# A change to a kernel

A Trainium2 kernel in raw Bass. Each change is traced through the code before it is run; then its result is given, and at the end why.

## The inputs

From the reference program:

~~~python
D_MODEL = 2048
BATCH = 1
SEQ = 256
DEPTH = 2
N_HEADS_MLA = 8
QK_NOPE_DIM = 128
QK_ROPE_DIM = 64
V_HEAD_DIM = 128
Q_LORA_RANK = 512
KV_LORA_RANK = 256
D_MLA = N_HEADS_MLA * V_HEAD_DIM
ROPE_THETA = 10000.0
Q_BLOCK = 128
POOL_WINDOWS = (2, 4, 8, 16)
N_POOL_GROUPS = 4
POOL_GROUP_DIM = 128
D_POOL = N_POOL_GROUPS * POOL_GROUP_DIM
N_CONV_HEADS = 4
CONV_HEAD_DIM = 128
D_CONV = N_CONV_HEADS * CONV_HEAD_DIM
CONV_WIDTH = 3
D_MIX = D_MLA + D_POOL + D_CONV
SPLIT_SIZES = (Q_LORA_RANK, KV_LORA_RANK, QK_ROPE_DIM, D_MLA, D_POOL, D_POOL, D_CONV, D_CONV, D_CONV, D_CONV)
D_IN_PROJ = sum(SPLIT_SIZES)
LN_EPS = 1e-5
RMS_EPS = 1e-6
DEEPNORM_ALPHA = (2 * DEPTH) ** 0.25
DEEPNORM_BETA = (8 * DEPTH) ** -0.25
DEPTH_2 = 1
HEAD_DIM = D_MODEL // 16
FOX_HEADS = 6
SWA_HEADS = 6
SWA_KV_HEADS = 2
MEM_HEADS = 4
MEM_LEN = 256
WINDOW = 128
D_FF = 5632
EPS = 1e-6
NEG_INF = -1e30
FOX_W = FOX_HEADS * HEAD_DIM
SWA_Q_W = SWA_HEADS * HEAD_DIM
MEM_W = MEM_HEADS * HEAD_DIM
def setup_inputs(seed=0):
    out = dict(first_inputs(seed))
    for name, value in second_inputs(seed + 1).items():
        if name != "x":
            out[name + "_2"] = value
    return out
def setup_inputs(seed=0):
    import zlib
    import numpy as np
    out = dict(_drawn_inputs(seed))
    spreads = {}
    factors = {'emb_ln_g': 4.604,
     'emb_ln_b': 4.037,
     'q_norm_g': 8.0,
     'kv_norm_g': 8.0,
     'pool_scale': 3.94,
     'b_out': 18.048,
     'ln_g': 3.582,
     'ln_b': 2.944,
     'ffn1_norm_2': 6.46,
     'mix_norm_2': 6.278,
     'mem_norm_2': 8.0,
     'fox_q_gain_2': 8.0,
     'fox_k_gain_2': 8.0,
     'swa_q_gain_2': 8.0,
     'swa_k_gain_2': 8.0,
     'swa_sinks_2': 31.352,
     'mem_q_gain_2': 8.0,
     'mem_k_gain_2': 8.0,
     'ffn2_norm_2': 7.394}
    for name, (base, spread) in spreads.items():
        noise = np.random.default_rng([zlib.crc32(name.encode()), seed]).standard_normal(out[name].shape)
        drawn = base * np.exp(spread * noise) if base else spread * noise
        out[name] = __import__('jax').numpy.asarray(drawn.astype(out[name].dtype))
    for name, factor in factors.items():
        out[name] = (out[name] * factor).astype(out[name].dtype)
    return out
~~~

## The kernel

This version passes the check below. Parts that the changes do not touch are left out, as marked.

~~~python
from contextlib import ExitStack
import numpy as np
import concourse.bass as bass
from concourse import mybir
F32 = mybir.dt.float32
F32R = mybir.dt.float32r
I32 = mybir.dt.int32
ALU = mybir.AluOpType
ACT = mybir.ActivationFunctionType
AX = mybir.AxisListType
P = 128
D = 2048
S = 256
KT = D // P
TB = S // P
# ... lines 16 to 19 left out
KQ, KKV = QLAT // P, KVLAT // P
GROUPS = 4
WINDOWS = (2, 4, 8, 16)
FOX, SWA, SWA_KV, MEM = 6, 6, 2, 4
# ... lines 24 to 28 left out
HALF = CT // 2
LN_EPS, RMS_EPS = 1e-5, 1e-6
# ... lines 31 to 56 left out
        self.name, self.n, self.pieces, self.tiles, self.groups = name, slabs, pieces, tiles, groups
# ... lines 58 to 60 left out
    for layer in range(DEPTH):
# ... lines 62 to 77 left out
        r.s0, r.t0, r.g0 = s, t, g
        s, t, g = s + r.n, t + r.tiles, g + r.n * r.groups
        r.kind = next((k for n, k in (("up", "tile"), ("down", "down"), ("uq", "uq"), ("uk", "uk"), ("uv", "uv"),
                                      ("pool", "pool"), ("mem_v", "natural"), ("nat", "natural"))
                       if r.name.startswith(n)), "tile")
        r.layer = int(r.name[-1]) if r.name[-1].isdigit() else 0
# ... lines 84 to 99 left out
REGIONS = plan()
REG = {r.name: r for r in REGIONS}
# ... lines 102 to 111 left out
    at = r.g0 + (s - r.s0) * r.groups
# ... lines 113 to 117 left out
LAYER_NORMS = ("emb", "ln0", "ln1")
SHIFT_TILES = 4
CUTS = ((0, 1), (1, 4), (4, 8), (8, 12), (12, 16))
FILLS = {"mem": "gv", "emb": "gg", "ln0": "gg", "ln1": "vv", "mix": "gv", "ffn2": "vv"}
NORMED_T = {}
_n = 0
for _name in NORMS:
    NORMED_T[_name] = _n
    _n += {"mem": KT, "mix": KT}.get(_name, len(CUTS) if _name in LAYER_NORMS else 0)
def high_count(name, kt):
    return KT * list(FILLS).index(name) + kt + 1
def low_count(name, kt):
    who, n = FILLS[name][kt % 2], 0
    for other, engines in FILLS.items():
        for k in range(KT if other != name else kt + 1):
# ... lines 133 to 144 stand in the diff
    put(slot + 2, "turn", n)
    put(last, "mixv", n)
MLA_ALL = DEPTH * HEADS
# ... lines 148 to 150 left out
def layer_steps(layer):
    steps = {}
    def put(slot, *step):
        for name, first in (("in_a", 0), ("uq", 16), ("uk", 20), ("uv", 21), ("in_b", 23), ("pool", 31),
                            ("in_c", 32), ("out", 48)):
# ... lines 156 to 183 stand in the diff
    def put(slot, *step):
        where = (("nat0", slot) if slot < 4 else ("heads", slot - 4) if slot < 28 else ("nat1", slot - 28)
                 if slot < 32 else ("after", slot - 32))
        steps.setdefault(where, []).append(step)
    put(1, "forget")
# ... lines 189 to 197 left out
def ffn_steps():
    steps = {}
# ... lines 200 to 215 left out
def build(nc, t):
    with ExitStack() as ctx:
        cursor = [(nc.sbuf_base + 31) // 32 * 32]
        def at(name, shape, dt, offset=None):
            size = int(np.prod(shape[1:])) * 4
            if offset is None:
                offset = cursor[0]
                cursor[0] += (size + 31) // 32 * 32
            return nc.alloc_sbuf_tensor_at(name, shape, dt, offset=offset)
# ... lines 225 to 231 left out
        work = cursor[0]
        cursor[0] += 63488
        KB = 1024
        memx = at("memx", [P, KT, S], F32, work)
# ... lines 236 to 243 stand in the diff
        hidden = at("hidden", [P, CT, 2 * S], F32R, work)
        lat = at("lat", [P, 8, S], F32, work)
        v_mla = at("v_mla", [P, TB, HEADS * P], F32, work)
        lats = at("lats", [P, KQ + KKV, 2 * S], F32R, work + 8 * KB)
        pooled = at("pooled", [P, GROUPS, 2 * S], F32R, work + 8 * KB)
        rope_t = at("rope_t", [P, 4, TB, S], F32, work + 8 * KB)
        branch = at("branch", [P, 4, S], F32, work + 32 * KB)
# ... lines 251 to 255 left out
        mix = at("mix", [P, KT, S], F32, work + 46 * KB)
# ... lines 257 to 261 left out
        gate = at("gate", [P, S], F32)
# ... lines 263 to 267 left out
        scale_a = at("scale_a", [P, 2 * S], F32)
        scale_b = at("scale_b", [P, 2 * S], F32)
        mean = at("mean", [P, S], F32)
        dummy = at("dummy", [P, 1], F32)
        cos = at("cos", [P, S], F32)
        sin = at("sin", [P, S], F32)
# ... lines 274 to 276 left out
        wfh = at("wfh", [P, KT, FOX], F32R)
        wfl = at("wfl", [P, KT, FOX], F32R)
        fz = at("fz", [P, 4, TB, FOX], F32)
# ... lines 280 to 287 stand in the diff
        acc = [bank(f"acc{i}", [P, 2 * S]) for i in range(2)]
        score = [bank(f"score{i}", [P, TB, S]) for i in range(2)]
        turn_ps = bank("turn_ps", [P, TB, S])
        head_ps = [bank(f"head_ps{i}", [P, 2 * S]) for i in range(2)]
        sums = bank("sums", [P, 2 * S])
        def sem(name):
            return ctx.enter_context(nc.semaphore(name))
        loaded = [sem(f"loaded{i}") for i in range(RAW)]
        highs = sem("highs")
        lows_a = sem("lows_a")
        lows_b = sem("lows_b")
        products = sem("products")
        low_ready = sem("low_ready")
        stored = sem("stored")
        dve_order, act_order = sem("dve_order"), sem("act_order")
# ... lines 303 to 314 stand in the diff
        lat_sq_done, lat_sums, lat_var, lat_root, lat_ready = (
            sem(n) for n in ("lat_sq_done", "lat_sums", "lat_var", "lat_root", "lat_ready"))
        roped = sem("roped")
        gate_exp, gated = sem("gate_exp"), sem("gated")
        pool_ready = sem("pool_ready")
        negmax = sem("negmax")
        scores_done, shifted, exps, probs, turns, turned_s, mixed, head_out = (
            sem(n) for n in ("scores_done", "shifted", "exps", "probs", "turns", "turned_s", "mixed", "head_out"))
        sink_exp = sem("sink_exp")
        pair_sq, pair_sum, pair_var, pair_ln, pair_exp, pair_done = (
            sem(n) for n in ("pair_sq", "pair_sum", "pair_var", "pair_ln", "pair_exp", "pair_done"))
        logit_rows = sem("logit_rows")
        wf_split, logits, logit_in, soft_exp, soft_ln, logf, cum_sum, cum_done, decay_sum, decay_done = (
            sem(n) for n in ("wf_split", "logits", "logit_in", "soft_exp", "soft_ln", "logf", "cum_sum", "cum_done",
                             "decay_sum", "decay_done"))
        mix_final, mix_h, mix_l = sem("mix_final"), sem("mix_h"), sem("mix_l")
        def p_(name, i=0, n=1):
            o, w = AT[name]
            assert i + n <= w
            return par[:, o + i:o + i + n]
        ident = p_("ident", 0, P)
        ones = p_("ones", 0, P)
# ... lines 337 to 339 left out
        def walk(eng, slot, between, chain=None):
# ... lines 341 to 377 left out
        def steps_at(r, k, i):
            return STEPS.get((r.name, k), []) if i is None else []
# ... lines 380 to 468 left out
        def _(eng):
# ... lines 470 to 472 left out
            for n in range(1, 4):
                eng.dma_start(memx[:, 4 * n:4 * n + 4, :], t["mem"][:, 4 * n:4 * n + 4, :]).then_inc(mem_in[n], 16)
            eng.dma_start(pos[:, :], t["positions"]).then_inc(pos_in, 16)
            def slot(r, k, i):
# ... lines 477 to 482 left out
                if r.name == "mem_k" and k == 1:
                    eng.dma_start(x[:, :, :], t["x"]).then_inc(x_in, 16)
                if r.name == "mem_k" and k == 3:
                    eng.dma_start(par[:, cut:NPAR], t["par"][:, cut:NPAR]).then_inc(masks_in, 16)
# ... lines 487 to 495 stand in the diff
            def product(bank_, hi, lo, moving, start, stop):
                eng.matmul(bank_[:, :], hi, moving, start=start, stop=False)
                return eng.matmul(bank_[:, S:2 * S], lo, moving[:, 0:S], start=False, stop=stop)
            def product_natural(bank_, still, hi, lo, b, start, stop):
                xh, xl = still[:, b * P:(b + 1) * P], still[:, S + b * P:S + (b + 1) * P]
                eng.matmul(bank_[:, :], xh, hi, start=start, stop=False)
                eng.matmul(bank_[:, :], xl, hi, start=False, stop=False)
                return eng.matmul(bank_[:, :], xh, lo, start=False, stop=stop)
            def sum_over_features(out, tiles):
                for n, a in enumerate(tiles):
# ... lines 506 to 513 stand in the diff
                    eng.wait_ge((lows_a, lows_b)[piece], val(s + 1, 4, i))
                def bank_free(tile, per):
                    if r.t0 + tile >= 2:
                        eng.wait_ge(stored, val(r.t0 + tile - 1, per, i))
                    return acc[(r.t0 + tile) % 2]
                def hl(b):
                    b += (8 - r.pieces[0]) * (b >= r.pieces[0])
                    return high[:, pos_, b * P:(b + 1) * P], low[:, pos_, b * P:(b + 1) * P]
# ... lines 522 to 527 stand in the diff
                            n = mix_split(r.name)
                            eng.wait_ge(mix_l, 4 * n + MIX_ORDER[n].index(b // 4) + 1)
                        if k == 0 and norms_before(r.name):
                            wait_split(eng, norms_before(r.name)[0], b)
                        last = product(a, *hl(b), in_mix(r)[:, b, :], b == 0, b == KT - 1)
                        if b % 8 == 7:
                            last.then_inc(products, 1)
                elif r.kind == "down":
# ... lines 536 to 538 left out
                    for b in range(HALF):
                        if b in (0, r.pieces[0]):
                            piece_ready(int(b > 0))
                        last = product(a, *hl(b), hidden[:, HALF * half + b, :], half == 0 and b == 0,
# ... lines 543 to 545 left out
                elif r.kind in ("uq", "uk"):
                    eng.wait_ge(lat_ready, r.layer + 1)
                    per, src = (KQ, 0) if r.kind == "uq" else (KKV, KQ)
                    for m in range(r.groups):
                        a = bank_free(k * r.groups + m, 0)
                        for b in range(per):
                            if m * per + b in (0, r.pieces[0]):
                                piece_ready(int(m * per + b > 0))
                            last = product(a, *hl(m * per + b), lats[:, src + b, :], b == 0, b == per - 1)
                        last.then_inc(products, 1)
                elif r.kind == "pool":
                    piece_ready(0)
                    piece_ready(1)
                    for g in range(GROUPS):
                        a = bank_free(g, 0)
                        eng.wait_ge(pool_ready, GROUPS * r.layer + g + 1)
                        product(a, *hl(g), pooled[:, g, :], True, True).then_inc(products, 1)
                elif r.kind == "uv":
                    piece_ready(0)
                    piece_ready(1)
                    for b in range(TB):
                        a = bank_free(TB * k + b, 0)
                        for c in range(KKV):
                            w = slice(c * 8 * P, c * 8 * P + 512)
                            last = product_natural(a, lats[:, KQ + c, :], high[:, pos_, w], low[:, pos_, w], b,
                                                   c == 0, c == KKV - 1)
# ... lines 572 to 577 stand in the diff
                            a = bank_free(tile, 0) if k % 4 == 0 and piece == 0 else acc[(r.t0 + tile) % 2]
                            for c in range(2 * piece, 2 * piece + 2):
                                w = slice(c * 512, (c + 1) * 512)
# ... lines 581 to 583 left out
                                last = product_natural(a, xs[:, kt, :], high[:, pos_, w], low[:, pos_, w], b,
                                                       kt == 0, kt == KT - 1)
                        last.then_inc(products, 1)
            def do(kind, *a):
# ... lines 588 to 608 left out
                elif kind == "forget":
# ... lines 610 to 613 left out
                    for kt in range(KT):
                        eng.matmul(sums[0:FOX, :], wfh[:, kt, :], xs[:, kt, :], start=(kt == 0), stop=False)
                        last = eng.matmul(sums[0:FOX, S:2 * S], wfl[:, kt, :], xs[:, kt, 0:S], start=False,
                                          stop=(kt == KT - 1))
                    last.then_inc(logits, 1)
                elif kind == "forget_turn":
                    eng.wait_ge(logit_rows, 1)
                    for b in range(TB):
                        last = eng.transpose(sums[:, 8 * b:8 * b + FOX], up[0:FOX, b * P:(b + 1) * P], ident[0:FOX, 0:FOX])
                    last.then_inc(logits, 1)
                elif kind == "decay":
                    h = a[0]
                    eng.wait_ge(logf, 1)
                    if h == 0:
                        for b in range(TB):
                            for c in range(TB):
                                last = eng.matmul(sums[:, 8 * b:8 * b + FOX], upto[:, c, b * P:(b + 1) * P],
# ... lines 631 to 635 left out
                    for c in range(TB):
                        last = eng.matmul(sums[:, 0:S], lf_rows[:, h, c, :], upto[:, c, :],
                                          start=(c == 0), stop=(c == TB - 1))
                    last.then_inc(decay_sum, 1)
                elif kind == "scores":
# ... lines 641 to 652 left out
                    for b in range(TB):
                        for m, (qc, kc) in enumerate(qk):
                            w = keys_seen(what, b)
                            last = eng.matmul(score[n % 2][:, b, 0:w], qc[:, b * P:(b + 1) * P], kc[:, 0:w],
                                              start=(m == 0), stop=(m == len(qk) - 1))
                    last.then_inc(scores_done, 1)
                elif kind == "turn":
# ... lines 660 to 663 left out
                    for b, c in blocks_seen(head_spec(n)[0]):
                        last = eng.transpose(turn_ps[:, c, b * P:(b + 1) * P], prob[:, n % 2, b, c * P:(c + 1) * P], ident)
                    last.then_inc(turns, 1)
                elif kind == "mixv":
# ... lines 668 to 672 left out
                    if what == "fox" and h >= 2:
                        eng.wait_ge(stored, REG["mixout"].t0)
                    o_ = 0 if what == "mem" else P
                    out_, pr = head_ps[n % 2], turned[:, n % TURNED, :, :]
                    eng.matmul(out_[:, 0:S], v[0], pr[:, 0, :], start=True, stop=False)
                    eng.matmul(out_[:, o_:S], v[1], pr[:, 1, o_:S], start=False, stop=True).then_inc(mixed, 1)
# ... lines 679 to 686 stand in the diff
                        if kt % 4 == 0:
                            eng.wait_ge(squares, kt // 4 + 1)
                        last = eng.matmul(sums[:, S:2 * S], ones, square[:, kt, :], start=(kt == 0), stop=(kt == KT - 1))
                    last.then_inc(sumsq, 1)
# ... lines 691 to 696 stand in the diff
                    eng.wait_ge(par_in, 16)
                for step in after_steps(name):
                    do(*step)
# ... lines 700 to 703 left out
        def _(eng):
            def split_high(piece, r, k, i):
                s = r.s0 + k
                n, at_ = r.pieces[piece], piece * r.pieces[0] * P
                eng.wait_ge(loaded[s % RAW], val(16 * (s // RAW + 1), 16, i))
                wait_slot_free(eng, r, k, i, piece)
                eng.activation(high[:, s % SPLIT, piece * 8 * P:(8 * piece + n) * P],
                               raw[:, s % RAW, at_:at_ + n * P], ACT.Copy).then_inc(highs, 1)
            def slot(r, k, i):
# ... lines 713 to 719 left out
                for nth, (tile, per, prod_, pper) in enumerate(tiles_done(r, k, i) + [(None,) * 4]):
# ... lines 721 to 732 left out
                    eng.activation(lowsum[:, T % 2, :], acc[T % 2][:, S:2 * S], ACT.Copy,
                                   scale=0.5 if r.kind == "down" else 1.0).then_inc(low_ready, 1)
                    if r.name[:2] == "up" and k % 2 == 0:
                        pair = r.pair0 + k // 2
                        eng.wait_ge(stored, val(T + 1, per, i))
                        if i is not None or pair:
                            eng.wait_ge(hidden_done, val(pair, 2, i))
                        eng.activation(silu_g[:, :], gate[:, :], ACT.Silu).then_inc(silu_done, 1)
                if nxt and early < 0:
                    split_high(0, *nxt)
            def take_root(name):
                eng.activation(dummy[:, :], ones[:, 0:1], ACT.Sqrt)
                eng.wait_ge(variance, N_OF[name] + 1)
                eng.activation(scale_b[:, 0:S], scale_a[:, 0:S], ACT.Sqrt).then_inc(root, 1)
# ... lines 747 to 752 stand in the diff
                    if kt == 0:
                        eng.wait_ge(products, REG["mixout"].g0)
                    eng.activation(xs[:, kt, 0:S], x[:, kt, :], ACT.Copy, scale=p_("ffn2_g", kt)).then_inc(split_h, 1)
                elif kind == "lat_square":
                    eng.wait_ge(stored, REG[f"in_a{a[0]}"].t0 + KQ + KKV)
                    eng.activation(lat_sq[:, :, :], lat[:, 0:KQ + KKV, :], ACT.Square).then_inc(lat_sq_done, 1)
                elif kind == "lat_scale":
                    eng.wait_ge(lat_var, a[0] + 1)
                    eng.activation(scale_b[:, :], scale_a[:, :], ACT.Sqrt).then_inc(lat_root, 1)
                elif kind == "silu":
                    n, dest = a
                    eng.wait_ge(stored, gate_stored(n))
# ... lines 765 to 784 left out
                elif kind == "exps":
# ... lines 786 to 788 left out
                    for b in range(TB):
                        pr = prob[:, n % 2, b, 0:keys_seen(what, b)]
                        eng.activation(pr, pr, ACT.Exp,
                                       bias=stat[:, n % 2, b:b + 1], accum_out=stat[:, n % 2, 2 + b:3 + b])\
# ... lines 793 to 807 left out
                elif kind == "mix_split":
# ... lines 809 to 812 left out
                    elif c == 2:
                        eng.wait_ge(mix_final, 2 * layer + 1)
                        eng.wait_ge(scores_done, HEADS * (layer + 1))
                        eng.wait_ge(products, REG[f"in_c{layer}"].g0)
# ... lines 817 to 820 left out
                    eng.activation(mixs[:, 4 * c:4 * c + 4, 0:S], mix[:, 4 * c:4 * c + 4, :], ACT.Copy).then_inc(mix_h, 1)
            def norm(name):
                if name == "ffn2":
                    do("gain", name, KT - 1)
                    return
                if name == "mem":
                    for n in range(4):
# ... lines 828 to 833 stand in the diff
                    g, b = ("emb_g", "emb_b") if name == "emb" else ("ln_g", "ln_b")
                    for n, (lo, hi) in enumerate(CUTS):
# ... lines 836 to 842 stand in the diff
                                continue
                            ins.then_inc(embedded, 1)
# ... lines 845 to 864 stand in the diff
                    n = mix_split(name)
                    for c in MIX_ORDER[n] if n == DEPTH else MIX_ORDER[n][3:]:
                        do("mix_split", n, c)
# ... lines 868 to 871 left out
        def _(eng):
            chain = Chain(eng, dve_order)
            step_ = chain.step
            def split_low(r, k, i):
                s = r.s0 + k
                w = slice(8 * P, (8 + r.pieces[1]) * P)
                eng.wait_ge(highs, val(2 * s + 2, 8, i))
                eng.tensor_tensor(low[:, s % SPLIT, w], raw[:, s % RAW, r.pieces[0] * P:r.blocks * P], high[:, s % SPLIT, w].bitcast(F32),
                                  ALU.subtract).then_inc(lows_b, 1)
# ... lines 881 to 888 left out
            def store(r, k, i, tile, per):
# ... lines 890 to 911 left out
                elif r.kind == "down":
                    xt = x[:, val(tile, per, i), :]
# ... lines 914 to 916 left out
                        add_squares("mix", late_moment, late_moment[:, 0:S], xt, i is None and tile == KT - 1)
                elif r.name[:3] == "out":
                    xt = x[:, tile, :]
                    step_(eng.scalar_tensor_tensor(out=xt, in0=xt, scalar=ALPHA, in1=first, op0=ALU.mult, op1=ALU.add))
                    done(eng.scalar_tensor_tensor(out=xt, in0=second, scalar=p_("b_out", KT * r.layer + tile), in1=xt,
                                                  op0=ALU.add, op1=ALU.add))
                elif r.name == "mixout":
# ... lines 924 to 936 stand in the diff
                    ins = eng.tensor_tensor(mix[:, 12 + g, :], mix[:, 12 + g, :], branch[:, 2, :], ALU.mult)
                    final(ins, 2 * r.layer + 2 if g == GROUPS - 1 else None)
                else:
                    done(eng.tensor_tensor(tile_dest(r, tile), first, second, ALU.add))
            def final(ins, count):
                if count:
                    ins.then_inc(mix_final, 1)
                    eng.wait_ge(mix_final, count)
                else:
                    step_(ins)
            def added(name, ins, last):
                if last:
                    ins.then_inc(moments_in, 1)
                    eng.wait_ge(moments_in, N_OF[name])
                else:
                    step_(ins)
            def add_squares(name, run, tmp, xt, last):
                step_(eng.tensor_tensor(tmp, xt, xt, ALU.mult))
                added(name, eng.tensor_tensor(run[:, S:2 * S], run[:, S:2 * S], tmp, ALU.add), last)
            def tile_there(name, kt):
                if name == "emb":
# ... lines 958 to 980 stand in the diff
                if low_count(name, kt)[0] != "v":
                    return
                eng.wait_ge(split_h, high_count(name, kt))
                hi = xs[:, kt, 0:S].bitcast(F32)
                if gain:
                    ins = eng.scalar_tensor_tensor(out=xs[:, kt, S:2 * S], in0=x[:, kt, :], scalar=p_(gain, kt), in1=hi,
                                                   op0=ALU.mult, op1=ALU.subtract)
                else:
                    ins = eng.tensor_tensor(xs[:, kt, S:2 * S], normed[:, kt, :], hi, ALU.subtract)
                ins.then_inc(split_l["v"], 1)
# ... lines 991 to 998 left out
            def do(kind, *a):
                if kind == "first_sum":
                    name, n = a[0], LAYER_NORMS.index(a[0])
                    tile_there(name, SHIFT_TILES - 1)
                    if name == "emb":
                        eng.wait_ge(split_l["g"], low_count("mem", KT - 2)[1])
                    for kt in range(1, SHIFT_TILES):
                        ins = eng.tensor_tensor(moment[:, 0:S], x[:, kt, :], x[:, 0, :] if kt == 1 else moment[:, 0:S], ALU.add)
# ... lines 1007 to 1009 left out
                elif kind == "shift":
                    n = LAYER_NORMS.index(a[0])
                    eng.wait_ge(first_sum, n + 1)
                    eng.tensor_scalar(shift[:, :], sums[:, 0:S], -1.0 / (SHIFT_TILES * P), None, ALU.mult)\
                        .then_inc(shifted_by, 1)
# ... lines 1015 to 1021 stand in the diff
                    variance_of(a[0])
                    step_(eng.reciprocal(factor[:, :], scale_b[:, 0:S]))
                elif kind == "lat_scale":
# ... lines 1025 to 1031 left out
                    for n in range(KQ + KKV):
                        g, o_ = (p_("q_g", KQ * layer + n), 0) if n < KQ else (p_("kv_g", KKV * layer + n - KQ), S)
# ... lines 1034 to 1092 left out
                elif kind == "headnorm":
                    p = a[0]
                    pair, gain = pair_of(p)
# ... lines 1096 to 1153 left out
            def shifted_scores(n):
# ... lines 1155 to 1161 left out
                if what == "fox":
                    eng.wait_ge(decay_done, FOX)
                    for b in range(TB):
                        w = keys_seen(what, b)
                        ins = eng.scalar_tensor_tensor(out=pr[:, b, 0:w], in0=sc[:, b, 0:w], scalar=cum[:, b, h:h + 1],
# ... lines 1167 to 1169 left out
                for b in range(TB):
                    w = keys_seen(what, b)
                    to, from_ = pr[:, b, 0:w], sc[:, b, 0:w]
                    if what == "mla":
                        ins = eng.scalar_tensor_tensor(out=to, in0=from_, scalar=MLA_SCALE, in1=causal[:, b, 0:w],
# ... lines 1175 to 1177 left out
                    elif what == "fox":
                        ins = eng.tensor_tensor(to, to, causal[:, b, 0:w], ALU.add)
                    else:
                        ins = eng.scalar_tensor_tensor(out=to, in0=dist[:, b, 0:w], scalar=-slope, in1=from_,
# ... lines 1182 to 1191 left out
            def softmax(n):
# ... lines 1193 to 1196 left out
                if what == "swa":
                    eng.wait_ge(sink_exp, h + 1)
                    step_(eng.tensor_tensor(total, total, stat[:, n % 2, 4:6], ALU.add))
                step_(eng.reciprocal(inv, total))
# ... lines 1201 to 1212 stand in the diff
                if name in LAYER_NORMS:
                    for n, (lo, hi) in enumerate(CUTS):
                        e = normed[:, lo:hi, :]
                        wide = [v.unsqueeze(1).to_broadcast([P, hi - lo, S]) for v in (mean[:, :], inv)]
# ... lines 1217 to 1232 stand in the diff
                    eng.scalar_tensor_tensor(out=normed[:, kt, :], in0=src[:, kt, :], scalar=p_(gain, kt),
                                             in1=inv, op0=ALU.mult, op1=ALU.mult).then_inc(normed_t, 1)
                    if kt > 2:
                        split_low_of(name, kt - 3)
                for kt in range(KT - 3, KT):
                    split_low_of(name, kt)
            def rope_angles():
                eng.wait_ge(pos_in, 16)
                eng.wait_ge(par_in, 16)
                a0, a1, turns_, r, m = (ang[:, n, :] for n in range(5))
                step_(eng.tensor_copy(r, pos[:, :]))
                step_(eng.tensor_scalar(a0, r, p_("inv_freq"), None, ALU.mult))
                step_(eng.tensor_scalar(turns_, a0, INV_2PI, MAGIC, ALU.mult, ALU.add))
                step_(eng.tensor_scalar(turns_, turns_, -MAGIC, None, ALU.add))
                for part in (PI_A, PI_B, PI_C):
                    step_(eng.scalar_tensor_tensor(out=a0, in0=turns_, scalar=-part, in1=a0, op0=ALU.mult, op1=ALU.add))
                step_(eng.tensor_scalar(a1, a0, float(np.pi / 2), None, ALU.add))
                step_(eng.tensor_scalar(m, a1, PI_IN, -2 * float(np.pi), ALU.is_gt, ALU.mult))
                step_(eng.tensor_tensor(a1, a1, m, ALU.add))
                step_(eng.tensor_scalar(a0, a0, PI_IN, -PI_IN, ALU.min, ALU.max))
# ... lines 1253 to 1260 stand in the diff
                if name == "in_a0":
                    eng.wait_ge(wf_in, 16)
                    flat_h = wfh[:, :, :].rearrange("p k f -> p (k f)")
                    step_(eng.tensor_copy(flat_h, wf[:, :]))
                    eng.tensor_tensor(wfl[:, :, :].rearrange("p k f -> p (k f)"), wf[:, :], flat_h.bitcast(F32),
                                      ALU.subtract).then_inc(wf_split, 1)
# ... lines 1267 to 1278 left out
        def _(eng):
            def split_low(r, k, i):
                s = r.s0 + k
                w = slice(0, r.pieces[0] * P)
                eng.wait_ge(highs, val(2 * s + 1, 8, i))
                eng.tensor_tensor(low[:, s % SPLIT, w], raw[:, s % RAW, w], high[:, s % SPLIT, w].bitcast(F32),
                                  ALU.subtract).then_inc(lows_a, 1)
# ... lines 1286 to 1289 left out
            def between(name):
                if name == "mem_k":
                    split_low(REG[name], 0, None)
                for n in norms_before(name):
# ... lines 1294 to 1301 stand in the diff
class Chain:
    def __init__(self, eng, sem):
        self.eng, self.sem, self.n, self.i, self.per = eng, sem, 0, None, 0
# ... lines 1305 to 1309 left out
    def step(self, ins):
        ins.then_inc(self.sem, 1)
        self.n += 1
        self.eng.wait_ge(self.sem, self.n if self.i is None else self.i * self.per + self.n)
# ... lines 1314 to 1325 left out
def layout(inp):
# ... lines 1327 to 1334 left out
    rest = [starts[n] + g * P + arange(P) for names in (("p", "gp"), ("gc", "ch", "cc", "cb"))
# ... lines 1336 to 1349 left out
        up = np.stack([_tiles(a[f"ffn{part}_{n}_2"][0]) for n in ("gate", "up")], 1)
# ... lines 1351 to 1354 left out
    cuts = np.cumsum([0, FOX * P, FOX * P, FOX * P, FOX, SWA * P, SWA_KV * P, SWA_KV * P, MEM * P])
# ... lines 1356 to 1375 left out
    values = dict(
        emb_g=_cols(a["emb_ln_g"]), emb_b=_cols(a["emb_ln_b"]), ffn1_g=_cols(a["ffn1_norm_2"]),
        mix_g=_cols(a["mix_norm_2"]), mem_g=_cols(a["mem_norm_2"]), ffn2_g=_cols(a["ffn2_norm_2"]),
        ln_g=_cols(a["ln_g"]), ln_b=_cols(a["ln_b"]), b_out=_cols(a["b_out"]), q_g=_cols(a["q_norm_g"]),
# ... lines 1380 to 1400 left out
~~~

## The check

Each version is built for the chip and then run in the instruction-level simulator with its race detector on. The run must end, and the outputs must be finite and agree with the reference within bounds. A version can fail by a data race, a semaphore race, a deadlock, NaN or inf, wrong values, a read of memory that it has not written, or a refusal by the build. The simulator fills memory that was never written with NaN and refuses most reads of bytes that still belong to an earlier tile.

## Change 1, to the kernel above

~~~diff
--- before.py
+++ after.py
@@ -133,12 +133,12 @@
             n += engines[k % 2] == who
         if other == name:
             return who, n
-MEM_STEPS = {("mem_k", 1): [("first_sum", "emb")], ("mem_k", 2): [("shift", "emb"), ("square", 0)],
-             ("mem_k", 3): [("headnorm", 0), ("moments", "emb", 0, 1, 2)],
-             ("mem_v", 0): [("square", 1), ("moments", "emb", 3, 4, 5)],
-             ("mem_v", 1): [("headnorm", 1), ("moments", "emb", 6, 7, 8)],
-             ("mem_v", 2): [("moments", "emb", 9, 10, 11)],
-             ("mem_v", 3): [("moments", "emb", 12, 13, 14, 15)]}
+MEM_STEPS = {("mem_k", 0): [("first_sum", "emb")], ("mem_k", 1): [("shift", "emb"), ("moments", "emb", 0, 2)],
+             ("mem_k", 2): [("square", 0), ("moments", "emb", 2, 5)],
+             ("mem_k", 3): [("headnorm", 0), ("moments", "emb", 5, 6)],
+             ("mem_v", 0): [("square", 1), ("moments", "emb", 6, 9)],
+             ("mem_v", 1): [("headnorm", 1), ("moments", "emb", 9, 10)],
+             ("mem_v", 2): [("moments", "emb", 10, 13)], ("mem_v", 3): [("moments", "emb", 13, KT)]}
 def head_steps(put, n, slot, last):
     put(slot, "scores", n)
     put(slot + 1, "exps", n)
@@ -156,28 +156,30 @@
             r = REG[f"{name}{layer}"]
             if first <= slot < first + r.n:
                 steps.setdefault((r.name, slot - first), []).append(step)
+    if layer == 0:
+        put(2, "tables")
     put(8, "lat_square", layer)
     put(9, "lat_scale", layer)
     put(10, "lat_split", layer)
     put(11, "rope_k", layer)
     put(23, "rope_q", layer)
     for j in range(HEADS):
-        put(9 + j if j < 7 else 23, "silu", 16 * layer + j, j)
+        put(9 + j if j < 7 else 24, "silu", 16 * layer + j, j)
     for h, slot in enumerate((24, 26, 28, 30, 33, 35, 38, 40)):
         head_steps(put, layer * HEADS + h, slot, slot + 3)
     for g in range(GROUPS):
         put(24 + 2 * g, "pool", layer, g)
-        put(25 + 2 * g, "silu", 16 * layer + 8 + g, 8 + g)
+        put(25 + 2 * g + (g == GROUPS - 1), "silu", 16 * layer + 8 + g, 8 + g)
         put(33 + 4 * g, "silu", 16 * layer + 12 + g, 12 + g)
         put(35 + 4 * g, "conv", layer, g)
+    put(32, "pool_last", layer)
     for slot, c in zip((44, 45, 46), MIX_ORDER[layer]):
         put(slot, "mix_split", layer, c)
     ln = f"ln{layer}"
     put(48 + 4, "first_sum", ln)
     put(48 + 5, "shift", ln)
-    put(48 + 5, "moments", ln, 0)
-    for k in range(6, KT):
-        put(48 + k, "moments", ln, *([k - 5, k - 1] if k < 10 else [k - 1]))
+    for k, lo, hi in [(5, 0, 2), (6, 2, 4), (7, 4, 6), (8, 6, 8)] + [(k, k - 1, k) for k in range(9, KT)]:
+        put(48 + k, "moments", ln, lo, hi)
     return steps
 def mix_steps():
     steps = {}
@@ -236,8 +238,8 @@
         square = at("square", [P, KT, S], F32, work + 16 * KB)
         mixs = at("mixs", [P, KT, 2 * S], F32R, work)
         moment = at("moment", [P, 2 * S], F32, work + 32 * KB)
-        moment_sq = at("moment_sq", [P, S], F32, work + 34 * KB)
-        shift = at("shift", [P, S], F32, work + 35 * KB)
+        moment_sq = at("moment_sq", [P, 3, S], F32, work + 34 * KB)
+        shift = at("shift", [P, S], F32, work + 37 * KB)
         factor = at("factor", [P, S], F32, work + 44 * KB)
         late_moment = at("late_moment", [P, 2 * S], F32, work + 46 * KB)
         normed = at("normed", [P, KT, S], F32, work + 46 * KB)
@@ -280,8 +282,8 @@
         cum = at("cum", [P, TB, FOX], F32)
         neg_sink = at("neg_sink", [P, SWA], F32)
         scale_c = at("scale_c", [P, 2 * S], F32)
-        pos = at("pos", [P, S], I32, work + 36 * KB)
-        ang = at("ang", [P, 5, S], F32, work + 37 * KB)
+        pos = at("pos", [P, S], I32, work + 38 * KB)
+        ang = at("ang", [P, 5, S], F32, work + 39 * KB)
         assert cursor[0] <= nc.sbuf_usable_end
         def bank(name, shape):
             return ctx.enter_context(nc.psum_tensor(name, shape, F32))
@@ -303,12 +305,14 @@
         par_in, masks_in, x_in, pos_in, wf_in = (sem(n) for n in ("par_in", "masks_in", "x_in", "pos_in", "wf_in"))
         mem_in = [sem(f"mem_in{n}") for n in range(4)]
         out_done = sem("out_done")
+        squared = sem("squared")
+        embedded_v = sem("embedded_v")
+        sum_in, mean_sum = sem("sum_in"), sem("mean_sum")
         first_in, first_sum, shifted_by, moments_in, squares, sumsq, variance, root, normed_t = (
             sem(n) for n in ("first_in", "first_sum", "shifted_by", "moments_in", "squares", "sumsq", "variance",
                              "root", "normed_t"))
         split_h = sem("split_h")
         split_l = {"g": sem("split_l_g"), "v": sem("split_l_v")}
-        ffn_squares = sem("ffn_squares")
         embedded = sem("embedded")
         angles, tables = sem("angles"), sem("tables")
         silu_done, hidden_done = sem("silu_done"), sem("hidden_done")
@@ -487,9 +491,11 @@
                     eng.dma_start(wf[:, :], t["wf"]).then_inc(wf_in, 16)
             def between(name):
                 if name == "end":
-                    eng.wait_ge(stored, REGIONS[-1].t0 + REGIONS[-1].tiles)
-                    eng.dma_start(t["out"], x[:, :, :]).then_inc(out_done, 16)
-                    eng.wait_ge(out_done, 16)
+                    cuts = (0, 8, 12, 14, 15, KT)
+                    for lo, hi in zip(cuts, cuts[1:]):
+                        eng.wait_ge(stored, REGIONS[-1].t0 + hi)
+                        eng.dma_start(t["out"][:, lo:hi, :], x[:, lo:hi, :]).then_inc(out_done, 16)
+                    eng.wait_ge(out_done, 16 * (len(cuts) - 1))
             walk(eng, slot, between)
         @block.tensor
         def _(eng):
@@ -506,8 +512,11 @@
                     last = eng.matmul(out, ones, a, start=(n == 0), stop=(n == len(tiles) - 1))
                 return last
             def slot(r, k, i):
-                for step in steps_at(r, k, i):
-                    do(*step)
+                steps = steps_at(r, k, i)
+                halfway = [x for x in steps if x[0] == "scores" and r.kind in ("tile", "natural")]
+                for step in steps:
+                    if step not in halfway:
+                        do(*step)
                 s = r.s0 + k
                 pos_ = s % SPLIT
                 def piece_ready(piece):
@@ -522,6 +531,9 @@
                 if r.kind == "tile":
                     a = bank_free(k, 4)
                     for b in range(KT):
+                        if b == 8:
+                            for step in halfway:
+                                do(*step)
                         if b % 8 == 0:
                             piece_ready(b // 8)
                         if k == 0 and mix_split(r.name) is not None and b % 4 == 0:
@@ -572,6 +584,8 @@
                         last.then_inc(products, 1)
                 else:
                     for piece in range(2):
+                        for step in halfway if piece else []:
+                            do(*step)
                         piece_ready(piece)
                         for b in range(TB):
                             tile = TB * (k // 4) + b
@@ -679,8 +693,7 @@
             def total_squares(name):
                 eng.wait_ge(moments_in, N_OF[name])
                 run = late_moment if name == "mix" else moment
-                o_ = 0 if name in LAYER_NORMS else S
-                eng.matmul(sums[:, o_:2 * S], ones, run[:, o_:2 * S], start=True, stop=True).then_inc(sumsq, 1)
+                eng.matmul(sums[:, S:2 * S], ones, run[:, S:2 * S], start=True, stop=True).then_inc(sumsq, 1)
             def norm(name):
                 if name == "mem":
                     for kt in range(KT):
@@ -691,6 +704,9 @@
                 elif name != "ffn2":
                     if name == "emb":
                         eng.wait_ge(pair_var, 2)
+                    if name in LAYER_NORMS:
+                        eng.wait_ge(sum_in, LAYER_NORMS.index(name) + 1)
+                        eng.matmul(sums[:, 0:S], ones, moment[:, 0:S], start=True, stop=True).then_inc(mean_sum, 1)
                     total_squares(name)
             def between(name):
                 if name == "mem_k":
@@ -747,6 +763,10 @@
             def do(kind, *a):
                 if kind == "factor":
                     take_root(a[0])
+                elif kind == "tables":
+                    eng.wait_ge(angles, 1)
+                    eng.activation(sin[:, :], ang[:, 0, :], ACT.Sin)
+                    eng.activation(cos[:, :], ang[:, 1, :], ACT.Sin).then_inc(tables, 1)
                 elif kind == "gain":
                     name, kt = a
                     eng.wait_ge(stored, REG["mixout"].t0 + kt + 1)
@@ -828,6 +848,9 @@
                         eng.wait_ge(mem_in[n], 16)
                         eng.activation(square[:, 4 * n:4 * n + 4, :], memx[:, 4 * n:4 * n + 4, :], ACT.Square)\
                             .then_inc(squares, 1)
+                    eng.wait_ge(par_in, 16)
+                    split_high(0, REG["mem_k"], 0, None)
+                    split_high(1, REG["mem_k"], 0, None)
                 take_root(name)
                 if name in LAYER_NORMS:
                     o_ = KT if name == "ln1" else 0
@@ -836,7 +859,8 @@
                         eng.wait_ge(normed_t, NORMED_T[name] + n + 1)
                         for kt in range(lo, hi):
                             gain, bias = p_(g, o_ + kt), p_(b, o_ + kt)
-                            ins = eng.activation(x[:, kt, :], normed[:, kt, :], ACT.Identity, bias=bias, scale=gain)
+                            if name == "ln1" or kt % 2 == 0:
+                                ins = eng.activation(x[:, kt, :], normed[:, kt, :], ACT.Identity, bias=bias, scale=gain)
                             if name != "ln1":
                                 eng.activation(xs[:, kt, 0:S], normed[:, kt, :], ACT.Identity, bias=bias, scale=gain)\
                                     .then_inc(split_h, 1)
@@ -845,20 +869,13 @@
                             eng.wait_ge(embedded, kt + 1)
                             eng.activation(xs[:, kt, 0:S], x[:, kt, :], ACT.Copy, scale=p_("ffn1_g", kt))\
                                 .then_inc(split_h, 1)
-                            eng.activation(square[:, kt, :], x[:, kt, :], ACT.Square).then_inc(ffn_squares, 1)
                 else:
                     for kt in range(KT):
                         eng.wait_ge(normed_t, NORMED_T[name] + kt + 1)
                         eng.activation(xs[:, kt, 0:S], normed[:, kt, :], ACT.Copy).then_inc(split_h, 1)
+                if name == "mem":
+                    split_high(0, REG["mem_k"], 1, None)
             def between(name):
-                if name == "mem_k":
-                    eng.wait_ge(par_in, 16)
-                    split_high(0, REG[name], 0, None)
-                    split_high(1, REG[name], 0, None)
-                    split_high(0, REG[name], 1, None)
-                    eng.wait_ge(angles, 1)
-                    eng.activation(sin[:, :], ang[:, 0, :], ACT.Sin)
-                    eng.activation(cos[:, :], ang[:, 1, :], ACT.Sin).then_inc(tables, 1)
                 for step in after_steps(name):
                     do(*step)
                 if mix_split(name) is not None:
@@ -924,13 +941,16 @@
                     xt = x[:, tile, :]
                     step_(eng.tensor_tensor(xt, first, xt, ALU.add))
                     done(eng.tensor_tensor(xt, xt, second, ALU.add), True)
-                    add_squares("ffn2", moment, moment_sq[:, :], xt, tile == KT - 1)
+                    add_squares("ffn2", moment, moment_sq[:, 0, :], xt, tile == KT - 1)
                 elif r.kind == "pool":
                     done(eng.tensor_tensor(gate[:, :], first, second, ALU.add), True)
-                    ins = eng.scalar_tensor_tensor(out=mix[:, 8 + tile, :], in0=gate[:, :],
-                                                   scalar=p_("pool_s", GROUPS * r.layer + tile),
-                                                   in1=mix[:, 8 + tile, :], op0=ALU.mult, op1=ALU.mult)
-                    final(ins, 2 * r.layer + 1 if tile == GROUPS - 1 else None)
+                    scale = p_("pool_s", GROUPS * r.layer + tile)
+                    if tile == GROUPS - 1:
+                        ins = eng.tensor_scalar(branch[:, 3, :], gate[:, :], scale, None, ALU.mult)
+                    else:
+                        ins = eng.scalar_tensor_tensor(out=mix[:, 8 + tile, :], in0=gate[:, :], scalar=scale,
+                                                       in1=mix[:, 8 + tile, :], op0=ALU.mult, op1=ALU.mult)
+                    step_(ins)
                 elif r.name[:4] == "in_c" and tile % 4 == 3:
                     done(eng.tensor_tensor(branch[:, 2, :], first, second, ALU.add), True)
                     g = tile // 4
@@ -958,23 +978,36 @@
                     eng.wait_ge(x_in, 16)
                 else:
                     eng.wait_ge(stored, input_region(name).t0 + kt + 1)
-            def moments(name, tiles):
-                for kt in tiles:
-                    tile_there(name, kt)
-                    e = normed[:, kt, :]
-                    step_(eng.tensor_tensor(e, x[:, kt, :], shift[:, :], ALU.add))
-                    step_(eng.tensor_tensor(moment[:, 0:S], moment[:, 0:S], e, ALU.add))
-                    add_squares(name, moment, moment_sq[:, :], e, kt == KT - 1)
+            def moments(name, lo, hi):
+                tile_there(name, hi - 1)
+                e = normed[:, lo:hi, :]
+                step_(eng.tensor_tensor(e, x[:, lo:hi, :], shift[:, :].unsqueeze(1).to_broadcast([P, hi - lo, S]), ALU.add))
+                for kt in range(lo, hi):
+                    ins = eng.tensor_tensor(moment[:, 0:S], moment[:, 0:S], normed[:, kt, :], ALU.add)
+                    if kt == KT - 1:
+                        ins.then_inc(sum_in, 1)
+                        eng.wait_ge(sum_in, LAYER_NORMS.index(name) + 1)
+                    else:
+                        step_(ins)
+                step_(eng.tensor_tensor(moment_sq[:, 0:hi - lo, :], e, e, ALU.mult))
+                for kt in range(lo, hi):
+                    added(name, eng.tensor_tensor(moment[:, S:2 * S], moment[:, S:2 * S], moment_sq[:, kt - lo, :], ALU.add),
+                          kt == KT - 1)
             def variance_of(name):
                 c = N_OF[name]
+                if name in LAYER_NORMS:
+                    eng.wait_ge(mean_sum, LAYER_NORMS.index(name) + 1)
+                    rest = scale_c[:, 0:S]
+                    step_(eng.tensor_scalar(mean[:, :], sums[:, 0:S], 1.0 / D, None, ALU.mult))
+                    step_(eng.scalar_tensor_tensor(out=rest, in0=mean[:, :], scalar=-1.0, in1=mean[:, :], op0=ALU.mult,
+                                                   op1=ALU.mult))
+                    step_(eng.tensor_scalar(rest, rest, LN_EPS, None, ALU.add))
                 eng.wait_ge(sumsq, c + 1)
-                eps = LN_EPS if name in LAYER_NORMS else RMS_EPS
-                ins = eng.tensor_scalar(scale_a[:, 0:S], sums[:, S:2 * S], 1.0 / D, eps, ALU.mult, ALU.add)
                 if name in LAYER_NORMS:
-                    step_(ins)
-                    step_(eng.tensor_scalar(mean[:, :], sums[:, 0:S], 1.0 / D, None, ALU.mult))
-                    step_(eng.tensor_tensor(moment_sq[:, :], mean[:, :], mean[:, :], ALU.mult))
-                    ins = eng.tensor_tensor(scale_a[:, 0:S], scale_a[:, 0:S], moment_sq[:, :], ALU.subtract)
+                    ins = eng.scalar_tensor_tensor(out=scale_a[:, 0:S], in0=sums[:, S:2 * S], scalar=1.0 / D, in1=rest,
+                                                   op0=ALU.mult, op1=ALU.add)
+                else:
+                    ins = eng.tensor_scalar(scale_a[:, 0:S], sums[:, S:2 * S], 1.0 / D, RMS_EPS, ALU.mult, ALU.add)
                 ins.then_inc(variance, 1)
                 eng.wait_ge(root, c + 1)
             def split_low_of(name, kt, gain=None):
@@ -1015,7 +1048,12 @@
                     eng.wait_ge(shifted_by, n + 1)
                     step_(eng.memset(moment[:, :], 0.0))
                 elif kind == "moments":
-                    moments(a[0], a[1:])
+                    moments(*a)
+                elif kind == "tables":
+                    rope_angles()
+                elif kind == "pool_last":
+                    last = mix[:, 8 + GROUPS - 1, :]
+                    final(eng.tensor_tensor(last, last, branch[:, 3, :], ALU.mult), 2 * a[0] + 1)
                 elif kind == "gain":
                     split_low_of(a[0], a[1], "ffn2_g")
                 elif kind == "factor":
@@ -1201,12 +1239,21 @@
                 for b in range(TB):
                     w = keys_seen(what, b)
                     eng.tensor_scalar(pr[:, b, 0:w], pr[:, b, 0:w], inv[:, b:b + 1], None, ALU.mult).then_inc(probs, 1)
+            def low_and_squares(n):
+                for kt in range(*CUTS[n]):
+                    split_low_of("ln1", kt, "ffn1_g")
+                if n > 1:
+                    lo, hi = CUTS[n]
+                    eng.wait_ge(squared, hi)
+                    step_(eng.tensor_tensor(square[:, 0:4, :], square[:, 0:4, :], square[:, lo:hi, :], ALU.add))
             def norm(name):
                 if name == "ffn2":
                     split_low_of(name, KT - 1, "ffn2_g")
                     return
                 if name in ("ln0", "ln1"):
-                    moments(name, [KT - 1])
+                    moments(name, KT - 1, KT)
+                if name == "mem":
+                    split_low(REG["mem_k"], 0, None)
                 variance_of(name)
                 inv = scale_a[:, 0:S]
                 step_(eng.reciprocal(inv, scale_b[:, 0:S]))
@@ -1217,16 +1264,18 @@
                         step_(eng.tensor_tensor(e, e, wide[0], ALU.subtract))
                         eng.tensor_tensor(e, e, wide[1], ALU.mult).then_inc(normed_t, 1)
                         if name == "ln1" and n:
-                            for kt in range(*CUTS[n - 1]):
-                                split_low_of(name, kt, "ffn1_g")
+                            low_and_squares(n - 1)
+                        for kt in range(lo, hi) if name != "ln1" else []:
+                            if kt % 2:
+                                eng.wait_ge(normed_t, NORMED_T[name] + n + 1)
+                                g, b = ("emb_g", "emb_b") if name == "emb" else ("ln_g", "ln_b")
+                                eng.tensor_scalar(x[:, kt, :], normed[:, kt, :], p_(g, kt), p_(b, kt), ALU.mult, ALU.add)\
+                                    .then_inc(embedded_v, 1)
                     if name == "ln1":
-                        for kt in range(*CUTS[-1]):
-                            split_low_of(name, kt, "ffn1_g")
-                        eng.wait_ge(ffn_squares, KT)
-                        step_(eng.tensor_tensor(moment[:, S:2 * S], square[:, 0, :], square[:, 1, :], ALU.add))
-                        for kt in range(2, KT):
-                            added("ffn1", eng.tensor_tensor(moment[:, S:2 * S], moment[:, S:2 * S], square[:, kt, :],
-                                                            ALU.add), kt == KT - 1)
+                        low_and_squares(len(CUTS) - 1)
+                        fold = square[:, 0:2, :]
+                        step_(eng.tensor_tensor(fold, fold, square[:, 2:4, :], ALU.add))
+                        added("ffn1", eng.tensor_tensor(moment[:, S:2 * S], square[:, 0, :], square[:, 1, :], ALU.add), True)
                     return
                 gain, src = ("mem_g", memx) if name == "mem" else ("mix_g", x)
                 for kt in range(KT):
@@ -1253,8 +1302,7 @@
                 eng.tensor_scalar(a1, a1, PI_IN, -PI_IN, ALU.min, ALU.max).then_inc(angles, 1)
             def between(name):
                 if name == "mem_k":
-                    split_low(REG[name], 0, None)
-                    rope_angles()
+                    eng.wait_ge(par_in, 16)
                     for g in ("fox_q", "swa_q", "mem_q"):
                         step_(eng.tensor_scalar(p_(g), p_(g), HEAD_SCALE, None, ALU.mult))
                     step_(eng.tensor_scalar(neg_sink[:, :], p_("sinks", 0, SWA), -1.0, None, ALU.mult))
@@ -1294,8 +1342,13 @@
                     y = x if n in LAYER_NORMS else normed
                     for kt in range(KT):
                         who, _ = low_count(n, kt)
+                        if n == "ln1":
+                            eng.wait_ge(embedded, kt + 1)
+                            eng.tensor_tensor(square[:, kt, :], x[:, kt, :], x[:, kt, :], ALU.mult).then_inc(squared, 1)
                         if who == "g":
                             eng.wait_ge(split_h, high_count(n, kt))
+                            if n in LAYER_NORMS and kt % 2:
+                                eng.wait_ge(embedded_v, KT // 2 * LAYER_NORMS.index(n) + kt // 2 + 1)
                             eng.tensor_tensor(xs[:, kt, S:2 * S], y[:, kt, :], xs[:, kt, 0:S].bitcast(F32),
                                               ALU.subtract).then_inc(split_l["g"], 1)
             walk(eng, slot, between)
~~~

### Trace

1. Hunks in order.
- MEM_STEPS: steps move a slot earlier; moments take (lo, hi).
- layer_steps: "tables" at slot 2, silu 7 to slot 24, last pool silu to 32, "pool_last" at 32, new moment ranges.
- moment_sq becomes [P,3,S] at 34-37 KB; shift 37, pos 38, ang 39-44 KB.
- Semaphores: squared, embedded_v, sum_in, mean_sum added; ffn_squares removed.
- Output DMA in five pieces.
- Tensor: "scores" run halfway through a slot (three hunks).
- total_squares writes only sums[:, S:2S]; a new matmul writes sums[:, 0:S], incrementing mean_sum.
- Scalar: "tables"; split_high moved into norm("mem"); odd x tiles skipped for emb and ln0; Square removed.
- Vector: last pool tile to branch[:,3]; moments and variance_of rewritten; pool_last; low_and_squares; odd x tiles written with embedded_v; rope_angles moved.
- GpSimd: squares for ln1; wait on embedded_v.

2. The sums bank. `sums = bank("sums", [P, 2 * S])` is 512 fp32, 2 KiB per partition. The Trainium skill, "PSUM — Partial Sum Buffer", states that a bank is 2 KiB. It also states that two engines on one bank and quadrant collide even on disjoint columns, so guards must go by bank. Both halves of sums are therefore one bank, on all four quadrants.

3. Tensor order for name = "emb" (LAYER_NORMS index 0):
- wait pair_var >= 2, wait sum_in >= 1;
- matmul A into `sums[:, 0:S]`, then_inc(mean_sum);
- total_squares: wait moments_in >= N_OF["emb"];
- matmul B into `sums[:, S:2 * S]`, then_inc(sumsq).

4. Vector order. The last emb call is moments("emb", 13, 16):
- kt = 15 add increments sum_in to 1;
- the squares into moment_sq[:, 0:3];
- the three adds, the last incrementing moments_in;
- later variance_of waits mean_sum >= 1, reads `sums[:, 0:S]` in `tensor_scalar(mean[:, :], sums[:, 0:S], 1.0 / D, ...)`, runs two more steps, and only then waits sumsq.

5. Is the read of sums[:, 0:S] ordered against matmul B? B needs A issued and moments_in, and moments_in is incremented before variance_of begins. The read needs mean_sum, which A gives. The read increments only dve_order, on which no printed tensor line waits. The wait on sumsq comes after the read. So neither B before the read nor the read before B is forced. The old code waited `sumsq` before both reads of sums, with a single matmul for both halves; that ordering goes with the removed block.

6. Timing for emb. The moments finish in slot mem_v 3, so sum_in and moments_in are both raised before the tensor engine leaves that slot's matmuls. A and B then issue back to back. A completes, mean_sum rises, and nothing holds the vector engine's read of the bank in variance_of until B, an fp32 matmul of 256 columns, has written it. The bytes are disjoint, the bank and quadrants are the same. This is a bank conflict between a tensor write and a vector read that nothing orders. It repeats for ln0 and ln1, where `moments(name, KT - 1, KT)` runs directly before variance_of.

7. Does B's `start=True` harm the mean? It clears written-bits, not data, and no accumulation follows on sums[:, 0:S]. Values stay intact apart from the collision.

8. Moment coverage. emb: 0-2, 2-5, 5-6, 6-9, 9-10, 10-13, 13-16, width at most 3, which fits moment_sq. ln: k=5..8 cover 0-8, k=9..15 cover 8-15, and norm adds 15-16. At k=8, tile_there(7) needs stored >= t0+8, tiles 0..7; the old code asked for tile k-1 = 7 at that slot too. Covered once each.

9. Variance. rest = -mean² + eps and scale_a = sumsq/D + rest, the same value as before. rest sits in scale_c; its other users are left out.

10. first_sum moved to (mem_k, 0). It waits x_in and split_l["g"] for mem. The x DMA issues in sync slot `k == 1` of mem_k; the waits in front of it are left out. With RAW slots to prefetch, slab 1 needs no product of slab 0, and the lows for mem come from the norm before the region. No cycle shows in the printed lines.

11. split_high moved. In norm("mem"), slab 0's highs now come before take_root. Vector split_low waits highs >= 2, which those two give, before variance_of. Slab 1's piece 0 comes after the copies. The count order 1, 2, 3 is unchanged; no cycle.

12. Tables. ang at 39-44 KB and pos at 38 KB are clear of moment_sq and shift, and end at factor (44 KB). Both now live until in_a0 slot 2. Work tensors on lines 251-255 are left out. pos is DMA-written at the start, while memx and square span 0-32 KB only.

13. embedded_v. emb odd kt gives counts 1..8, ln0 gives 9..16. GpSimd waits 8·index + kt//2 + 1: kt=1 gives 1, kt=15 gives 8, ln0 kt=1 gives 9. These match. Even tiles: GpSimd reads x after split_h of the following activation on the scalar engine, the pairing printed as unchanged context. For ln0 `p_(g, kt)` has offset 0, as o_ does. For odd kt in emb and ln0, `ins` is stale but `continue` skips its use.

14. ln1 squares. GpSimd waits embedded >= kt+1 and increments squared. low_and_squares(2) waits squared >= 8, which covers tiles 0-7, then adds 4:8 into 0:4; n=3 and n=4 add 8:12 and 12:16. The folds give the total of all 16. square (16-32 KB) was last used as mixs, read by the out matmuls, which finished before the stores that lead to embedded. Closed.

15. pool_last. branch[:,3] is written in slot 31 and read in slot 32 on the same engine with step_ between. The silu for gate 11 is put at slot 32 before pool_last in the list. The vector half of silu is left out. branch[:,3] is at 35-36 KB, inside moment_sq, unused between moments and the out region. The in_c stores into branch start with slot 33's tile, after its steps or on left-out lines.

16. Output DMA. The waits are t0+8, 12, 14, 15, 16, final out_done >= 80, which needs all five in full. Each piece reads only stored tiles.

17. Halfway scores write the score banks in the middle of an acc group. These are different banks, so the written-bits of acc are untouched. Their waits are left out; a cycle cannot be shown.

18. Weighing. The certain fault on the printed lines is step 5: the vector read of sums[:, 0:S] and matmul B into the same bank carry no ordering, first met at the emb norm, early in the run. Possible deadlocks in steps 10 and 17 rest on unseen lines and rank lower. The forecast is a data race as a PSUM bank conflict on sums; a pass would require tracking by byte only.

Verdict before the run: it fails with a data race (chance of passing: 22 in 100).

### Result

The version failed with a data race.

~~~text
PsumBankConflict: PSUM bank conflict (core 0): DVE READ(sums) and the earlier PE WRITE(sums) both use PSUM bank 7, partitions 0-31, and nothing orders them: the earlier instruction is PE instruction #245 and engine DVE is only synchronized with PE instructions through #244.
Prior Instruction I-1508 :  PE Matmult wait:S[moments_in]>=1 out=[dt.float32@sums_set+256:[[512, 128], [1, 256]]] in=[dt.float32@moment_59_set+256:[[512, 128], [1, 256]], dt.float32@par_95_set+399:[[2063, 128], [1, 128]]] start_tensor_calc=True stop_tensor_calc=True tile_size=(128, 128) tile_position=(0, 0)  update:S[sumsq]++1
Current Instruction I-14280 : DVE TensorScalarPtr wait:S[mean_sum]>=1 out=[dt.float32@mean_91_set:[[256, 128], [1, 256]]] in=[dt.float32@sums_set:[[512, 128], [1, 256]], 0.00048828125] op0=AluOpType.mult reverse0=False op1=AluOpType.bypass reverse1=False apply_transpose=False is_tensor_scalar_addr=False is_scalar_tensor_tensor=False is_tensor_tensor_scan=False negate_second_output=False  update:S[dve_order]++1
~~~

## Trying a fix

Step 5 found this: PE #245 is matmul B (updates `sumsq`), and DVE, waiting on `mean_sum`, is synchronized only through #244, matmul A. B must wait for the mean's read. Gating B there keeps the early mean and covers emb, ln0 and ln1.

~~~diff
--- before.py
+++ after.py
@@ -308,5 +308,5 @@
         squared = sem("squared")
         embedded_v = sem("embedded_v")
-        sum_in, mean_sum = sem("sum_in"), sem("mean_sum")
+        sum_in, mean_sum, mean_read = sem("sum_in"), sem("mean_sum"), sem("mean_read")
         first_in, first_sum, shifted_by, moments_in, squares, sumsq, variance, root, normed_t = (
             sem(n) for n in ("first_in", "first_sum", "shifted_by", "moments_in", "squares", "sumsq", "variance",
@@ -708,4 +708,5 @@
                         eng.wait_ge(sum_in, LAYER_NORMS.index(name) + 1)
                         eng.matmul(sums[:, 0:S], ones, moment[:, 0:S], start=True, stop=True).then_inc(mean_sum, 1)
+                        eng.wait_ge(mean_read, LAYER_NORMS.index(name) + 1)
                     total_squares(name)
             def between(name):
@@ -999,5 +1000,6 @@
                     eng.wait_ge(mean_sum, LAYER_NORMS.index(name) + 1)
                     rest = scale_c[:, 0:S]
-                    step_(eng.tensor_scalar(mean[:, :], sums[:, 0:S], 1.0 / D, None, ALU.mult))
+                    eng.tensor_scalar(mean[:, :], sums[:, 0:S], 1.0 / D, None, ALU.mult).then_inc(mean_read, 1)
+                    eng.wait_ge(mean_read, LAYER_NORMS.index(name) + 1)
                     step_(eng.scalar_tensor_tensor(out=rest, in0=mean[:, :], scalar=-1.0, in1=mean[:, :], op0=ALU.mult,
                                                    op1=ALU.mult))
~~~

`mean_read` rises when the read of `sums[:, 0:S]` completes, so matmul B starts only afterwards; the same wait orders `mean` for the next vector line. The chain A, read, B, `sumsq` has no cycle, because `moments_in` rises before `variance_of`. Counts are 1, 2, 3 for emb, ln0 and ln1. One more semaphore is used. The remaining risk is a later fault that the early stop hid: the moved tables, the halfway scores or the reuse of `scale_c`. Chance of passing: 77 in 100.

The patched version passed the check.

The run confirms that ordering matmul B after the mean's read cures the conflict and that none of the feared later faults shows; the patched version was not run on a chip. The patch gives up the overlap of B with that read and with whatever the vector engine runs between its last `moments` call and the read. "B must wait for the mean's read" is too strong: reading the mean after the `sumsq` wait would also order the pair, but would lose the early mean.

## Why change 1 failed

The rule comes from the Trainium skill, "PSUM — Partial Sum Buffer": two engines on one bank and quadrant collide even on disjoint columns. That page states that the chip raises a collision error and readers mostly get wrong data, so on a chip the mean could come out wrong when the two overlap (not run). Before the change, one matmul filled both halves, and `eng.wait_ge(sumsq, c + 1)` stood before both reads.

The trace in hindsight. Steps 2 and 5 decided it, and both hold.

Step 1 is false in "steps move a slot earlier" as a statement about all of MEM_STEPS: first_sum and shift move one slot, the first moments move two (from mem_k 3 to mem_k 1), and the square and headnorm steps stay where they were. Nothing in the verdict rested on it. Step 9's "the same value as before" holds in algebra only: the fp32 terms are now rounded in another order.

Step 6's timing was a guess the check does not need. Steps 9, 10, 12, 15 and 17 rested partly on left-out lines. The patched version keeps the lines those steps discuss, apart from the mean's read and its wait, so the deadlock doubts of steps 10 and 17 did not occur in the simulator. Step 18's doubt is settled: for two engines on one PSUM bank and quadrant, tracking is not by byte only.

To carry over. When one matmul into a PSUM tile is split in two so that one half can be read early, check whether both halves share a 2 KiB bank and a 32-partition quadrant. If they do, the early read and the second matmul must be ordered, for instance by a wait of either one on the other, or the half read early must sit in another bank or in other quadrants. The same goes for any two accesses to one bank and quadrant by two different engines among tensor, scalar and vector.
